# A change to a kernel

A Trainium2 kernel in raw Bass. Each change is traced through the code before it is run; then its result is given, and at the end why.

## The inputs

From the reference program:

~~~python
D_MODEL = 1024
BATCH = 1
SEQ = 512
DEPTH = 1
N_HEADS = 8
HEAD_DIM = 64
ATTN_WIDTH = N_HEADS * HEAD_DIM
MOBA_BLOCK = 256
MOBA_TOPK = 3
Q_CHUNK = 128
POOL_WINDOWS = (2, 4, 8, 16)
N_POOL_GROUPS = len(POOL_WINDOWS)
POOL_WIDTH = D_MODEL // 2
POOL_GROUP_IN = POOL_WIDTH // N_POOL_GROUPS
POOL_GROUP_OUT = D_MODEL // N_POOL_GROUPS
N_BRANCHES = 2
IN_PROJ_WIDTH = 3 * ATTN_WIDTH + POOL_WIDTH + N_BRANCHES * D_MODEL
N_EXPERT_GROUPS = 4
EXPERTS_PER_GROUP = 8
N_EXPERTS = N_EXPERT_GROUPS * EXPERTS_PER_GROUP
TOP_K_INNER = 2
EXPERT_HIDDEN = 256
N_ADA = 6
EPS = 1e-6
kernel_name = "hybrid_moba_pool_hiermoe_adaln"
_drawn_inputs = setup_inputs
def setup_inputs(seed: int = 0) -> dict:
    key = jax.random.key(seed)
    ks = jax.random.split(key, 24)
    f32 = jnp.float32
    L, D = DEPTH, D_MODEL
    def nrm(k, shape, s):
        return jax.random.normal(k, shape, f32) * s
    return {
        "x": nrm(ks[0], (BATCH, SEQ, D), 1.0),
        "c": nrm(ks[1], (BATCH, D), 1.0),
        "w_ada": nrm(ks[2], (L, D, N_ADA * D), 0.5 * D ** -0.5),
        "b_ada": nrm(ks[3], (L, N_ADA * D), 0.01),
        "norm1": 1.0 + nrm(ks[4], (L, D), 0.05),
        "w_in": nrm(ks[5], (L, D, IN_PROJ_WIDTH), D ** -0.5),
        "q_norm": 1.0 + nrm(ks[6], (L, HEAD_DIM), 0.05),
        "k_norm": 1.0 + nrm(ks[7], (L, HEAD_DIM), 0.05),
        "w_attn_up": nrm(ks[8], (L, ATTN_WIDTH, D), ATTN_WIDTH ** -0.5),
        "w_pool": nrm(ks[9], (L, N_POOL_GROUPS, POOL_GROUP_IN, POOL_GROUP_OUT), POOL_GROUP_IN ** -0.5),
        "pool_scale": 1.0 + nrm(ks[10], (L, D), 0.1),
        "w_out": nrm(ks[11], (L, D, D), D ** -0.5),
        "norm2": 1.0 + nrm(ks[12], (L, D), 0.05),
        "w_router_g": nrm(ks[13], (L, D, N_EXPERT_GROUPS), D ** -0.5),
        "b_router_g": nrm(ks[14], (L, N_EXPERT_GROUPS), 0.01),
        "w_router_e": nrm(ks[15], (L, D, N_EXPERTS), D ** -0.5),
        "b_router_e": nrm(ks[16], (L, N_EXPERTS), 0.01),
        "w1": nrm(ks[17], (L, N_EXPERT_GROUPS, EXPERTS_PER_GROUP, D, EXPERT_HIDDEN), D ** -0.5),
        "w3": nrm(ks[18], (L, N_EXPERT_GROUPS, EXPERTS_PER_GROUP, D, EXPERT_HIDDEN), D ** -0.5),
        "w2": nrm(ks[19], (L, N_EXPERT_GROUPS, EXPERTS_PER_GROUP, EXPERT_HIDDEN, D), EXPERT_HIDDEN ** -0.5),
    }
def setup_inputs(seed=0):
    import zlib
    import numpy as np
    out = dict(_drawn_inputs(seed))
    spreads = {}
    factors = {'b_ada': 4.5,
     'norm1': 5.324,
     'q_norm': 8.0,
     'k_norm': 8.0,
     'pool_scale': 3.319,
     'norm2': 3.939,
     'b_router_g': 8.0,
     'b_router_e': 8.0}
    for name, (base, spread) in spreads.items():
        noise = np.random.default_rng([zlib.crc32(name.encode()), seed]).standard_normal(out[name].shape)
        drawn = base * np.exp(spread * noise) if base else spread * noise
        out[name] = __import__('jax').numpy.asarray(drawn.astype(out[name].dtype))
    for name, factor in factors.items():
        out[name] = (out[name] * factor).astype(out[name].dtype)
    return out
~~~

## The kernel

This version passes the check below. Parts that the changes do not touch are left out, as marked.

~~~python
from contextlib import ExitStack
import concourse.bass as bass
from concourse import mybir
F32 = mybir.dt.float32
F32R = mybir.dt.float32r
BF16 = mybir.dt.bfloat16
I32 = mybir.dt.int32
ALU = mybir.AluOpType
ACT = mybir.ActivationFunctionType
AX = mybir.AxisListType
P = 128
T, D = 512, 1024
TT, KT = T // P, D // P
HEADS, HD = 8, 64
AW = HEADS * HD
HP = AW // P
PW = D // 2
WINDOWS = (2, 4, 8, 16)
NG, EPG = 4, 8
E = NG * EPG
F = 256
FT = F // P
SLOTS = 64
PAIRS = E // 2
MAXB = 2 * T // SLOTS
EPS = 1e-6
NEG = -1e30
# ... lines 28 to 33 stand in the diff
def hybrid_trunk(nc, x, c, w_ada, b_ada, norm1, w_in, q_norm, k_norm, w_attn_up, w_pool, pool_scale, w_out,
                 norm2, w_router_g, b_router_g, w_router_e, b_router_e, w1, w3, w2, out):
    x_v = x.rearrange("b (t p) d -> (b t) p d", p=P)
    out_v = out.rearrange("b (t p) d -> (b t) p d", p=P)
    ada_v = w_ada.rearrange("l (p k) n -> (l p) k n", k=KT)
    bada_v = b_ada.rearrange("l (j p k) -> (l p) j k", k=KT, p=P)
    win_v = w_in.rearrange("l (k p) n -> (l p) k n", p=P)
    wup_v = w_attn_up.rearrange("l (k p) n -> (l p) k n", p=P)
    wout_v = w_out.rearrange("l (k p) n -> (l p) k n", p=P)
    w1_v = w1.rearrange("l g e (p k) f -> (l g e) p (k f)", k=KT)
    w3_v = w3.rearrange("l g e (p k) f -> (l g e) p (k f)", k=KT)
    w2_v = w2.rearrange("l g e (p k) n -> (l g e) p (k n)", k=FT)
    xn2_d = nc.dram_tensor("xn2_scratch", (T, D), F32).ap()
    mod_d = nc.dram_tensor("mod_scratch", (2, D), F32).ap()
    y_d = nc.dram_tensor("y_scratch", (2 * T, D), F32).ap()
    y2_d = nc.dram_tensor("y_overflow", (2 * T, D), F32).ap()
    ctx = ExitStack()
    with ctx:
        def sb(name, shape, dt=F32):
            return ctx.enter_context(nc.sbuf_tensor(name, shape, dt))
        def sem(name):
            return ctx.enter_context(nc.semaphore(name))
        bank = ctx.enter_context(nc.psum_tensor("bank", [P, 8, CH], F32))
        xs = sb("xs", [P, TT, D])
# ... lines 58 to 60 left out
        late = sb("late", [P, 2 * 6144])
# ... lines 62 to 65 left out
        ROUTE = 3 * TT * E + 4 * E + 2 * TT
# ... lines 67 to 76 left out
        wr = sb("wr", [P, KT, NG + E])
        br = sb("br", [1, NG + E])
# ... lines 79 to 91 left out
        gidx = sb("gidx", [P, PAIRS], I32)
        sidx = sb("sidx", [P, PAIRS], I32)
        slotv = sb("slotv", [P, PAIRS, 4])
# ... lines 95 to 131 left out
        AR = arena[:, :]
        OU = late[:, 0:8192]
        MG = late[:, 8192:12288]
        mergedT = MG.rearrange("p (k t) -> p k t", k=KT)
        slot = [carve(AR, 0, 4096), OU[:, 0:4096], OU[:, 4096:8192], carve(AR, 4096, 4096),
                carve(AR, 18432, 4096)]
        qT = carve(AR, 8192, HP, T)
        kT = carve(AR, 10240, HP, T)
        vt = carve(AR, 12288, TT, AW)
        pT = carve(AR, 14336, 4, T)
        attnT = carve(AR, 16384, HP, T)
        sg = carve(AR, 18432, KT, T)
        qn = carve(AR, 22528, 2, AW)
        PT = carve(AR, 22528, 2, 2, TT, P)
        pw = sg[:, 2:4, :].rearrange("p a (b n) -> p (a b) n", b=2)
        ptmp = [sg[:, 4, :], sg[:, 5, :]]
        zeros = sg[:, 6, :]
        rows = [acc[:, v, 0:CH] for v in range(2)]
        sqbuf = probs[:, 0, 0, :]
        xn = MG.rearrange("p (t d) -> p t d", t=TT)
        xn2 = hT[:, :, :].rearrange("p a b -> p (a b)").rearrange("p (t d) -> p t d", t=TT)
        h2T = probs[:, :, :, :].rearrange("p a b c -> p (a b c)").rearrange("p (u k t) -> p u k t", u=2, k=KT)
# ... lines 154 to 159 stand in the diff
        xg = [HT[:, 0:D], HT[:, D:2 * D]]
        xgT = [carve(HT, 3072, KT, P), carve(HT, 2048, KT, P)]
        xg_of = lambda q: PR[:, D:2 * D] if q == 1 else xg[q % 2]
        xgT_of = lambda q: carve(PR, 0, KT, P) if q == 0 else xgT[q % 2]
        place0 = carve(g1b[:, :], 0, TT, 2, SLOTS)
        place = []
        for qs, starts in zip(IDX_GROUPS, ([g1b[:, 512 + 128 * t:] for t in range(TT)],
                                           [HT[:, 128 * t:] for t in range(TT)],
                                           [acc[:, 1, :], HT[:, 3072:], g1b[:, :], PR[:, 0:]])):
            e_ = 2 * len(qs)
            place.append([b[:, 0:e_ * SLOTS // 2].bitcast(BF16).rearrange("p (e s) -> p e s", e=e_) for b in starts])
        c32 = carve(PR, 1024, KT, 32)
        vecs = PR[0:32, 1280:1280 + P]
        halves = xv[:, 6:8]
        mod_rows = route[:, 0:CH]
        mod_cols = cols[:, 10:12, :]
        absb = carve(PR, 0, 2, CH)
        hs = [carve(g1b[:, :], 768, F), carve(g1b[:, :], 512, F)]
        hidT = carve(g1b[:, :], 0, 2, FT, P)
        th = carve(g1b[:, :], 0, 2, FT, SLOTS)
        sl = carve(g1b[:, :], 256, 2, FT, SLOTS)
        hid = carve(g1b[:, :], 512, 2, FT, SLOTS)
        iota_s = iotas[:, 0:SLOTS]
        iota_e = iotas[:, 64:64 + E]
        iota_g = iotas[:, 96:96 + NG]
        iota_b = iotas[:, 100:100 + MAXB]
        ring = [AR[:, 6144 * s:6144 * (s + 1)] for s in range(4)] + [late[:, 0:6144], late[:, 6144:12288]]
# ... lines 187 to 190 left out
        yg = carve(AR, 12288, TT, 2, D)
        yHL = nc.alloc_sbuf_tensor_at("y_parts", [P, LAST, 2, D], F32R, offset=arena_at + 4 * 20480)
        spreadT = nc.alloc_sbuf_tensor_at("slot_to_token", [P, LAST, TT, P], F32R, offset=hT_at + 4 * 1024)
# ... lines 194 to 212 left out
        em, eq1, maskf, rm = (work(TT, E) for _ in range(4))
        maskm = work(TT * E // 2).bitcast(BF16).rearrange("p (t e) -> p t e", t=TT)
        sums = work(TT * PAIRS * 2).bitcast(BF16).rearrange("p (t q c) -> p t q c", t=TT, q=PAIRS)
        tokg = work(PAIRS)
        work = worker(route[:, :], ROUTE)
        oh1, oh2, rk = (work(TT, E) for _ in range(3))
        cnt = work(E)
        nx = [work(E) for _ in range(3)]
        xsum = st[:, 0:2 * MAXB].rearrange("p (h b) -> p h b", h=2)
        posf = work(2, TT)
        xcmp = carve(wr[:, :, :].rearrange("p k n -> p (k n)"), 0, E // 2, MAXB)
        xem = wr[:, :, :].rearrange("p k n -> p (k n)")[:, 0:TT * E].rearrange("p (t e) -> p t e", t=TT)
# ... lines 225 to 317 left out
        w13_loaded = [sem(f"w13_loaded{i}") for i in range(RING)]
# ... lines 319 to 332 left out
        y_done = sem("y_done")
        y_drained = sem("y_drained")
        y_stored = [sem(f"y_stored{i}") for i in range(3)]
        yg_loaded = [sem(f"yg_loaded{i}") for i in range(TT)]
# ... lines 337 to 368 left out
        out_ready = sem("out_ready")
# ... lines 370 to 375 left out
        def overflow_blocks(eng, n, body, before=None, after=None):
# ... lines 377 to 383 left out
        def all_pairs(step, before_last=None, near_end=None):
            for q in range(PAIRS):
                if q == PAIRS - RING // 2 and before_last:
                    before_last()
                if q == PAIRS - 1 and near_end:
                    near_end()
# ... lines 390 to 407 left out
        def _(sp):
            sp.dma_start(cols[:, C_, :], c.rearrange("b (p k) -> (b p) k", k=KT)).then_inc(c_loaded, 16)
            for n, k in enumerate(CHUNKS):
                if n == 1:
                    for t in range(TT):
                        sp.dma_start(xs[:, t, :], x_v[t]).then_inc(x_loaded[t], 16)
                if n >= 4:
                    before = [m for m in range(n) if SLOT[m] == SLOT[n]]
                    old = CHUNKS[before[-1]] if before else None
                    if old is None:
                        pass
                    elif old[0] == "in":
# ... lines 420 to 422 left out
                        elif units <= U_P:
# ... lines 424 to 426 left out
                    elif old in ADA_NOW:
# ... lines 428 to 438 left out
                elif k[0] == "in":
                    src = win_v[:, :, CH * k[1]:CH * (k[1] + 1)]
                    dst = slot[SLOT[n]].rearrange("p (k n) -> p k n", k=KT)
                elif k[0] == "up":
                    src = wup_v
                    dst = slot[SLOT[n]].rearrange("p (k n) -> p k n", k=HP)
                else:
                    src = wout_v[:, :, CH * k[1]:CH * (k[1] + 1)]
                    dst = slot[SLOT[n]].rearrange("p (k n) -> p k n", k=KT)
                sp.dma_start(dst, src).then_inc(slot_loaded[SLOT[n]], 16)
            sp.wait_ge(side_drained, len(SIDE))
            def load13(e, s):
                sp.dma_start(w13[s][:, 0].rearrange("p k f -> p (k f)"), w1_v[e]).then_inc(w13_loaded[s], 16)
                sp.dma_start(w13[s][:, 1].rearrange("p k f -> p (k f)"), w3_v[e]).then_inc(w13_loaded[s], 16)
            def load13_half(e, s, half):
                n = KT * F // 2
                for w, src in enumerate((w1_v, w3_v)):
                    dst = w13[s][:, w].rearrange("p k f -> p (k f)")[:, n * half:n * (half + 1)]
                    sp.dma_start(dst, src[e][:, n * half:n * (half + 1)]).then_inc(
                        w13_loaded[s] if half else w13_first[s // 2], 16)
            def load2(e, fts=range(FT)):
                s = e % RING2
                if s < RING2 - 1:
                    if s < RING:
                        dst = ring[s][:, 0:2 * D] if s == 1 else ring[s][:, 4096:4096 + 2 * D]
                    else:
                        dst = extra[:, 0:2 * D]
                    sp.dma_start(dst, w2_v[e]).then_inc(w2_loaded[s], 16)
# ... lines 467 to 477 stand in the diff
                    load2(e + j)
            load13(0, 0)
            load2(0)
            load13(3, 3)
            load2(3)
            sp.wait_ge(yo_done, TT)
            load13(1, 1)
            load13(4, 4)
            load2(6)
            load2(7, range(1))
            for t in range(TT):
                if t == TT - 1:
                    sp.wait_ge(yo_done, 2 * TT)
                    load2(1)
                sp.wait_ge(xn2_ready, t + 1)
                sp.dma_start(xn2_d[P * t:P * (t + 1), :], xn2[:, t, :]).then_inc(xn2_stored, 16)
            load13(2, 2)
            load2(2)
            load2(4)
            load13(5, 5)
            load2(5)
            for q in range(2):
                for half in range(2):
                    sp.wait_ge(*((ab_done, q + 1) if half else (ab_half, q + 1)))
                    for s in (2 * q, 2 * q + 1):
                        load13_half(RING + s, s, half)
# ... lines 504 to 511 stand in the diff
                                 (w3_v, w13[0][:, 1].rearrange("p k f -> p (k f)")),
                                 (w2_v, ring[0][:, 4096:4096 + 2 * D])):
# ... lines 514 to 523 stand in the diff
                             ysb[1].unsqueeze(1).broadcast_to([P, 2 * T // P, D])).then_inc(y2_zeroed, 16)
            def overflow_rows():
                sp.wait_ge(x_all_stored, 1)
                for t in range(TT):
                    sp.dma_start(yg[:, t], y2_d[2 * P * t:2 * P * (t + 1), :].rearrange("(p j) d -> p j d", j=2)
                                 ).then_inc(y2_loaded, 16)
# ... lines 530 to 536 stand in the diff
            for n in range(2 * TT):
                t, w = n % TT, slice(CH * (n // TT), CH * (n // TT + 1))
                sp.wait_ge(out_ready, n + 1)
                sp.dma_start(out_v[t][:, w], xs[:, t, w]).then_inc(out_stored, 16)
            sp.wait_ge(out_stored, 16 * 2 * TT)
        @block.tensor
        def _(pe):
            mm = nc.tensor.matmul
            def chunk_here(k):
                pe.wait_ge(slot_loaded[slot_of(k)], 16 * turn_of(k))
            def x_transposes(ks, t):
                for k in ks:
                    last = nc.tensor.transpose(bank[:, k, P * t:P * (t + 1)],
                                               xn[:, t, P * k:P * (k + 1)], ident[:, :])
                last.then_inc(xT_ready, 1)
            def unit_half(u, h):
                ch = IN[u // 4]
                w = slot[slot_of(ch)].rearrange("p (k n) -> p k n", k=KT)
                if h == 0:
                    if u >= U_P:
                        pe.wait_ge(wL_ready, u - U_P + 1)
                    elif u == 0:
                        chunk_here(ch)
# ... lines 560 to 562 left out
                for k in range(4 * h, 4 * h + 4):
# ... lines 564 to 573 left out
                    elif u < U_P:
# ... lines 575 to 631 left out
            def side(*k):
# ... lines 633 to 636 left out
                elif n == FIRST_A + 1:
                    pe.wait_ge(attn_drained, STEPS)
                elif n > 0:
# ... lines 640 to 644 left out
                elif k[0] == "B":
# ... lines 646 to 651 left out
                elif k[0] == "cols":
# ... lines 653 to 669 left out
            def ada_rows(v, part_half):
                n = 2 * v + part_half
                w = slot[n].rearrange("p (k n) -> p k n", k=4)
                for kk in range(4):
                    if n == 3 and kk == 0:
                        pe.wait_ge(first_half_loaded, 16)
                    elif n < 3 or kk == 2:
# ... lines 677 to 739 left out
            def project(t, h):
# ... lines 741 to 743 left out
                ts = slice(P * t, P * (t + 1))
                for k in range(KT):
                    if t == 0:
                        pe.wait_ge(oL_ready, KT * h + k + 1)
                    mm(bank[:, n % 2, :], mH[:, k, ts], w_out_high(h, k), start=k == 0, stop=False)
                    mm(bank[:, n % 2, :], mH[:, k, ts], oL[:, h, k, :], start=False, stop=False)
                    last = mm(bank[:, n % 2, :], mL[:, k, ts], w_out_high(h, k), start=False, stop=k == KT - 1)
# ... lines 751 to 767 left out
            def project_first():
# ... lines 769 to 774 left out
                for t in range(2):
                    ts = slice(P * t, P * (t + 1))
# ... lines 777 to 779 left out
                    mm(bank[:, t, :], mH[:, KT - 1, ts], w_out_high(0, KT - 1), start=False, stop=False)
                    for k in range(KT):
                        if t == 0:
                            pe.wait_ge(mL_ready, k + 1)
                        mm(bank[:, t, :], mL[:, k, ts], w_out_high(0, k), start=False, stop=False)
# ... lines 785 to 814 left out
            def slot_sums(g, pairs=None):
                pe.wait_ge(place_ready, g + 1)
                for q in pairs or IDX_GROUPS[g]:
# ... lines 818 to 822 left out
                    if q >= STORED:
                        i = q - STORED
# ... lines 825 to 840 left out
            def gather_transposes(q):
                pe.wait_ge(xg_loaded[q % 2], 16 * ((q + 1) // 2))
                pe.wait_ge(xgT_ready, X0 + q)
                pe.wait_ge(xgT_act, q)
                for k in range(KT):
                    last = nc.tensor.transpose(bank[:, k // 4, P * (k % 4):P * (k % 4 + 1)],
                                               xg_of(q)[:, P * k:P * (k + 1)], ident[:, :])
                last.then_inc(xt_ready, 1)
            def gate_up(q):
                slots = [(2 * q + x) % RING for x in range(2)]
                if q in (RING // 2, RING // 2 + 1):
                    pe.wait_ge(w13_first[q - RING // 2], 64)
                for s in slots:
                    pe.wait_ge(w13_loaded[s], 32 * (2 * q // RING + 1))
                if q >= 1:
                    pe.wait_ge(xgT_ready, X0 + q + 1)
                    pe.wait_ge(xgT_act, q + 1)
                if q >= 2:
                    pe.wait_ge(hs_ready, q - 1)
                for k in range(KT):
                    if q == 0 and k == KT // 2:
                        first_rows(range(KT // 2, KT))
                        pe.wait_ge(xgT_act, 1)
                    if q == 0 and k < KT // 2:
                        pe.wait_ge(xgT_ready, k + 1)
                    for x, s in enumerate(slots):
                        last = mm(bank[SLOTS * x:SLOTS * (x + 1), 2 + q % 2, :].rearrange("p (w f) -> p w f", w=2),
                                  xgT_of(q)[:, k, SLOTS * x:SLOTS * (x + 1)], w13[s][:, :, k, :],
                                  start=k == 0, stop=k == KT - 1)
                    if q < 2 and k == KT // 2 - 1:
                        last.then_inc(ab_half, 1)
                    if q == 0 and k == KT - 3:
                        gather_transposes(1)
                    if q == 0 and k == KT - 2:
                        slot_sums(1)
# ... lines 876 to 882 stand in the diff
                pe.wait_ge(hs_ready, q + 1)
                if q >= 2:
                    pe.wait_ge(hid_ready, q - 1)
                for ft in range(FT):
# ... lines 887 to 893 stand in the diff
                slots2 = [(2 * q + x) % RING2 for x in range(2)]
                for s in slots2:
                    pe.wait_ge(w2_loaded[s], (16 if s < RING2 - 1 else 32) * (2 * q // RING2 + 1))
                if q >= 1:
                    pe.wait_ge(y_drained, q)
                for h in range(2):
                    for ft in range(FT):
                        for x, s in enumerate(slots2):
                            last = mm(bank[SLOTS * x:SLOTS * (x + 1), 6 + h, :],
                                      hidT[:, q % 2, ft, SLOTS * x:SLOTS * (x + 1)],
# ... lines 904 to 920 stand in the diff
            counts = []
            keep_warm(1, 5)
            pe.wait_ge(place0_ready, 1)
            first_rows(range(2))
# ... lines 925 to 936 stand in the diff
                pe.wait_ge(yL_ready, 2 + h)
                for n in range(TT * h, TT * (h + 1)):
                    spread(PAIRS - 1, n)
            def overflow(b):
                pe.wait_ge(x_place, b + 1)
                for n in range(2 * TT):
                    mm(bank[0:SLOTS, 0, 0:2], xplace[:, n, :], tokc[:, n % TT, :],
                       start=n == 0, stop=n == 2 * TT - 1)
                for n in range(TT, 2 * TT):
                    last = mm(bank[0:SLOTS, 0, 2:3], xplace[:, n, :], onesb[:, 0:1],
                              start=n == TT, stop=n == 2 * TT - 1)
                last.then_inc(x_idx_psum, 1)
                pe.wait_ge(x_rows, 16 * b + 16)
                for k in range(KT):
                    last = nc.tensor.transpose(bank[:, k // 4, P * (k % 4):P * (k % 4 + 1)],
                                               xg[0][:, P * k:P * (k + 1)], ident[:, :])
                last.then_inc(x_rowsT, 1)
                pe.wait_ge(x_in, b + 1)
                pe.wait_ge(x_loaded_w, 48 * b + 48)
                for k in range(KT):
                    r = slice(SLOTS * (k % 2), SLOTS * (k % 2 + 1))
                    last = mm(bank[r, 2, :].rearrange("p (w f) -> p w f", w=2), xgT[0][:, k, 0:SLOTS],
# ... lines 959 to 974 left out
        def _(act):
# ... lines 976 to 986 left out
            for t in range(TT):
                act.wait_ge(x_loaded[t], 16)
                sc.activation(xn[:, t, :], xs[:, t, :], ACT.Square, accum_out=st[:, t:t + 1]).then_inc(x_sq, 1)
# ... lines 990 to 1032 left out
            for u in range(UNITS):
# ... lines 1034 to 1036 left out
                if u in (1, U_V - 1):
# ... lines 1038 to 1042 left out
                    for k in range(KT):
                        if c_ == 2 and k < KT - 1:
                            act.wait_ge(cH_used, k + 1)
                        elif c_ == 2:
# ... lines 1047 to 1068 left out
                elif u < U_P:
                    sc.copy(vt[:, u - U_V, :], bank[:, u % 2, :]).then_inc(unit_drained_act, 1)
                elif u < U_GP:
# ... lines 1072 to 1107 left out
            def square(t):
# ... lines 1109 to 1111 left out
                sc.activation(xn2[:, t, :], xs[:, t, :], ACT.Square,
# ... lines 1113 to 1134 left out
            def modulate_gathered(q):
                if q >= 1:
                    act.wait_ge(xt_ready, q + 1)
                if q >= 2:
                    act.wait_ge(ab_done, q - 1)
                for k in range(KT // 2, KT):
                    if q == 0 and k == KT - 4:
                        act.wait_ge(x0_done, 3)
                    if q == 0 and k == KT - 2:
                        act.wait_ge(xt_ready, 1)
                    src = bank[:, 1, P * (k % 4):P * (k % 4 + 1)] if q else first_bank(k)
                    last = sc.activation(xgT_of(q)[:, k, :], src, ACT.Identity,
                                         bias=ab2[:, 1, k:k + 1], scale=ab2[:, 0, k:k + 1])
                last.then_inc(xgT_act, 1)
            def hidden_tanh(q):
                act.wait_ge(ab_done, q + 1)
                if q >= 2:
                    act.wait_ge(hT_done, q - 1)
                sc.activation(hs[q % 2], bank[:, 2 + q % 2, 0:F], ACT.Tanh, scale=0.5).then_inc(th_ready, 1)
            def hidden_copy(q):
                act.wait_ge(hT_done, q + 1)
                if q >= 2:
                    act.wait_ge(y_done, q - 1)
                sc.copy(hidT[:, q % 2].rearrange("p f s -> p (f s)"),
                        bank[:, 4 + q % 2, 0:FT * P]).then_inc(hid_ready, 1)
# ... lines 1160 to 1170 stand in the diff
                sc.copy(yHL[:, i, 0, w], ysb[(STORED + i) % 3][:, w]).then_inc(yH_ready, 1)
            counts = []
            def near_end():
                counts.append(overflow_count(act))
                for h in range(2):
                    y_high(0, h)
            act.wait_ge(yo_drained, 2 * TT)
# ... lines 1178 to 1184 stand in the diff
                act.wait_ge(x_ab, b + 1)
                sc.copy(absb[:, 0, :], bank[:, 2, :]).then_inc(x_ab_drained, 1)
                act.wait_ge(x_st, b + 1)
                sc.activation(th[:, 0].rearrange("p f s -> p (f s)"), bank[:, 4, 0:FT * SLOTS],
                              ACT.Tanh, scale=0.5).then_inc(x_th, 1)
            overflow_blocks(act, counts[0], overflow)
        @block.vector
        def _(dve):
            v = nc.vector
            count = [0]
            def link(ins):
                count[0] += 1
                ins.then_inc(chain, 1)
                dve.wait_ge(chain, count[0])
            def ada(i, steps=range(4)):
                k = ADA[i]
                part, half = k[1], k[2]
                b = {2: 0, 3: 1, 4: 0, 5: 1}[part]
                w = slot[slot_of(k)].rearrange("p (k n) -> p k n", k=4)
                if steps[0] == 0:
                    dve.wait_ge(slot_loaded[slot_of(k)], 16 * turn_of(k))
                    if half == 0 and part == 4:
                        dve.wait_ge(side_done, 2)
                    if half == 0 and part == 5:
# ... lines 1209 to 1232 left out
            for t in range(TT):
                v.tensor_scalar(xn[:, t, :], xs[:, t, :], st[:, 12 + t:13 + t], None, ALU.mult).then_inc(xn_ready, 1)
            dve.wait_ge(small_loaded, 16 * SMALL)
            link(v.tensor_scalar(qkg[:, 0:1], qkg[:, 0:1], HD ** -0.5, None, ALU.mult))
            def norm_cols(src, nrow, dst, jb_scale, jb_shift, done):
                link(v.tensor_tensor(dst[:, 1, :], src[:, 8:16], cols[:, BA + jb_shift, :], ALU.add))
                link(v.tensor_tensor(dst[:, 0, :], src[:, 0:8], cols[:, BA + jb_scale, :], ALU.add))
                v.scalar_tensor_tensor(out=dst[:, 0, :], in0=dst[:, 0, :], scalar=1.0, in1=cols[:, nrow, :],
                                       op0=ALU.add, op1=ALU.mult).then_inc(done, 1)
# ... lines 1242 to 1308 left out
            def side(*k):
# ... lines 1310 to 1316 left out
                elif k[0] == "cols":
                    r = slice(64 * k[1], 64 * (k[1] + 1))
                    v.tensor_copy(mod_rows[r], bank[r, b, :]).then_inc(side_drained, 1)
                elif k[0] == "B":
# ... lines 1321 to 1405 left out
            def residual(t, h):
# ... lines 1407 to 1413 left out
                v.tensor_tensor(xs[:, t, w], tmp, xs[:, t, w], ALU.add).then_inc(yo_drained, 1)
# ... lines 1415 to 1425 left out
            for t in range(TT + 1):
# ... lines 1427 to 1430 left out
                if t < TT:
# ... lines 1432 to 1435 left out
                    v.tensor_scalar(xn2[:, t, :].rearrange("q (k p) -> q p k", k=KT),
                                    xs[:, t, :].rearrange("q (p k) -> q p k", k=KT), st[:, 44 + t:45 + t], None,
# ... lines 1438 to 1441 left out
            S4, S32 = [P, TT, NG], [P, TT, E]
            lg = bank[:, 6, 0:TT * 36].rearrange("p (t n) -> p t n", t=TT)
            gl, el = lg[:, :, 0:NG], lg[:, :, NG:NG + E]
# ... lines 1445 to 1458 left out
            first_max(em, best1, E, iota_e, S32, eq1, score1, oh1)
# ... lines 1460 to 1462 left out
            first_max(em, best2, E, iota_e, S32, eq1, score1, oh2)
# ... lines 1464 to 1466 left out
            v.tensor_copy(sums[:, :, :, 0:2], tokb[:, :, :].unsqueeze(2).broadcast_to([P, TT, PAIRS, 2]))
            link(v.tensor_tensor(maskf, oh1, oh2, ALU.add))
            dve.wait_ge(rank_ready, 1)
            ranks = bank[:, 7, 0:TT * E].rearrange("p (t e) -> p t e", t=TT)
            link(v.scalar_tensor_tensor(out=rm.rearrange("p t e -> p (t e)"), in0=bank[:, 7, 0:TT * E],
# ... lines 1472 to 1476 left out
            def one_hot(g, ts):
                qs = IDX_GROUPS[g]
                es, n = slice(2 * qs[0], 2 * qs[-1] + 2), 2 * len(qs)
                for t in ts:
# ... lines 1481 to 1498 left out
            def weights_of_last():
                es, S = slice(2 * STORED, E), [P, TT, 2 * LAST]
# ... lines 1501 to 1507 left out
            def weights_by_slot():
# ... lines 1509 to 1514 left out
                v.tensor_copy(toks, tokg[:, STORED:PAIRS])
# ... lines 1516 to 1519 left out
            def modulate_gathered(q):
                if q >= 1:
                    dve.wait_ge(xt_ready, q + 1)
                if q >= 2:
                    dve.wait_ge(ab_done, q - 1)
                for k in range(KT // 2):
                    if q == 0 and k % 2 == 0:
                        dve.wait_ge(x0_done, k // 2 + 1)
                    src = bank[:, k // 4, P * (k % 4):P * (k % 4 + 1)] if q else first_bank(k)
                    last = v.tensor_scalar(xgT_of(q)[:, k, :], src,
                                           ab2[:, 0, k:k + 1], ab2[:, 1, k:k + 1], ALU.mult, ALU.add)
                    if q == 0 or k == KT // 2 - 1:
                        last.then_inc(xgT_ready, 1)
# ... lines 1533 to 1539 left out
            def drain_y(q):
                dve.wait_ge(y_done, q + 1)
                if q >= 3:
                    dve.wait_ge(y_stored[q % 3], 16 * (q // 3))
                for h in range(2):
                    w = slice(CH * h, CH * (h + 1))
                    last = v.tensor_tensor(ysb[q % 3][:, w], bank[:, 6 + h, :], g2b[:, w], ALU.mult)
                last.then_inc(y_drained, 1)
            def drain_last(i, halves_=range(2)):
                q = STORED + i
                dve.wait_ge(y_stored[q % 3], 16 * (q // 3))
                for h in halves_:
                    w = slice(CH * h, CH * (h + 1))
                    if q == PAIRS - 1 and h == 0:
# ... lines 1554 to 1562 left out
            def y_low(i, h):
                w = slice(CH * h, CH * (h + 1))
                dve.wait_ge(yH_ready, 2 * i + h + 1)
                last = v.tensor_tensor(yHL[:, i, 1, w], ysb[(STORED + i) % 3][:, w], yHL[:, i, 0, w].bitcast(F32),
                                       ALU.subtract)
                if i == 1 or h == 1:
                    last.then_inc(yL_ready, 1)
            def add_stored(t):
                for j in range(2):
                    last = v.scalar_tensor_tensor(out=xs[:, t, :], in0=yg[:, t, j, :], scalar=cw[:, j, t:t + 1],
                                                  in1=xs[:, t, :], op0=ALU.mult, op1=ALU.add)
                    link(last)
                return last
            counts = []
            def near_end():
                counts.append(overflow_count(dve))
                dve.wait_ge(tok_iota, 1)
                for i in range(LAST):
                    last = v.tensor_scalar(spreadT[:, i].rearrange("p t q -> p (t q)"), iota_t, toks[:, i:i + 1], None,
                                           ALU.is_equal)
                last.then_inc(spreadT_ready, 1)
            def step(q):
                if q == 1:
# ... lines 1586 to 1598 stand in the diff
            link(v.tensor_reduce(gsum, gexp, AX.X, ALU.add))
            link(v.reciprocal(gsum, gsum))
            dve.wait_ge(exp_out, 2)
            link(v.tensor_scalar(best1, edif, 1.0, None, ALU.add))
            link(v.reciprocal(best1, best1))
            link(v.tensor_tensor(cw[:, 0, :], best1, gsum, ALU.mult))
            link(v.tensor_tensor(cw[:, 1, :], cw[:, 0, :], edif, ALU.mult))
            weights_of_last()
            dve.wait_ge(xt_ready, 1)
            dve.wait_ge(xn2_stored, 16 * TT)
            one_hot(1, range(TT))
            modulate_gathered(1)
            indices(1)
            one_hot(2, range(1, 3))
            dve.wait_ge(ab_done, 1)
            one_hot(2, range(3, TT))
            def overflow_counts():
                link(v.tensor_scalar(nx[0], cnt, float(SLOTS), None, ALU.is_gt))
                for m in range(2, T // SLOTS):
                    link(v.scalar_tensor_tensor(out=nx[0], in0=cnt, scalar=float(SLOTS * m), in1=nx[0],
                                                op0=ALU.is_gt, op1=ALU.add))
                link(v.tensor_copy(nx[1], nx[0]))
                cur, s = 1, 1
                while s < E:
                    nxt = 3 - cur
                    v.tensor_copy(nx[nxt][:, 0:s], nx[cur][:, 0:s])
                    link(v.tensor_tensor(nx[nxt][:, s:E], nx[cur][:, s:E], nx[cur][:, 0:E - s], ALU.add))
                    cur, s = nxt, 2 * s
                incl = nx[cur]
                for h in range(2):
                    half = incl[:, E // 2 * h:E // 2 * (h + 1)]
                    S = [P, E // 2, MAXB]
# ... lines 1631 to 1633 left out
                link(v.tensor_scalar(xsum[:, 0, :], xsum[:, 0, :], float(E - 1), None, ALU.min))
                v.tensor_copy(xtab[:, 0:MAXB], xsum[:, 0, :])
                link(v.tensor_copy(xtab[:, MAXB:MAXB + 1], incl[:, E - 1:E]))
                v.tensor_scalar(xbase[:, :], cnt[:, 0:1], 0.0, float(E * SLOTS - 1), ALU.mult,
                                ALU.add).then_inc(xtab_ready, 1)
                dve.wait_ge(xtab_ready, 1)
                link(v.tensor_tensor(cnt, incl, nx[0], ALU.subtract))
                link(v.tensor_scalar(cnt, cnt, float(SLOTS), float((E - 1) * SLOTS), ALU.mult, ALU.add))
                link(v.tensor_scalar(nx[cur], iota_e, -float(SLOTS), float(E * SLOTS), ALU.mult, ALU.add))
                e64 = nx[cur]
                link(v.tensor_tensor(cnt, cnt, e64, ALU.subtract))
                link(v.tensor_scalar(xem, rk, float(SLOTS), None, ALU.is_ge))
                link(v.tensor_tensor(xem, xem, cnt.unsqueeze(1).broadcast_to(S32), ALU.mult))
                link(v.tensor_tensor(rk, rk, e64.unsqueeze(1).broadcast_to(S32), ALU.add))
                link(v.tensor_tensor(rk, rk, xem, ALU.add))
                for j, oh in enumerate((oh1, oh2)):
                    link(v.tensor_tensor(xem, rk, oh, ALU.mult))
                    link(v.tensor_reduce(posf[:, j, :], xem, AX.X, ALU.add))
            all_pairs(step, overflow_counts, near_end)
            for h in range(2):
                drain_last(1, range(h, h + 1))
            for h in range(2):
# ... lines 1656 to 1666 stand in the diff
                dve.wait_ge(x_steps, 8 * b + 1)
                v.tensor_tensor(xplace, bc(xrel[:, :], [P, 2 * TT, SLOTS], 2),
                                iota_s.unsqueeze(1).broadcast_to([P, 2 * TT, SLOTS]), ALU.is_equal).then_inc(x_place, 1)
                v.tensor_scalar(xbase[:, :], xbase[:, :], float(SLOTS), None, ALU.add).then_inc(x_steps, 1)
                dve.wait_ge(x_steps, 8 * b + 2)
                dve.wait_ge(x_idx_psum, b + 1)
                r = slice(0, SLOTS)
                v.tensor_copy(xv[r, 0:3], bank[r, 0, 0:3]).then_inc(x_steps, 1)
                dve.wait_ge(x_steps, 8 * b + 3)
                v.tensor_tensor(xv[r, 3:4], xv[r, 0:1], xv[r, 1:2], ALU.add).then_inc(x_steps, 1)
                dve.wait_ge(x_steps, 8 * b + 4)
                v.tensor_scalar(xv[r, 4:5], xv[r, 3:4], 0.0, float(OUT_OF_BOUNDS), ALU.is_equal,
                                ALU.mult).then_inc(x_steps, 1)
                dve.wait_ge(x_steps, 8 * b + 5)
                v.scalar_tensor_tensor(out=xv[r, 5:6], in0=xv[r, 4:5], scalar=-1.0, in1=xv[r, 3:4], op0=ALU.add,
                                       op1=ALU.add).then_inc(x_steps, 1)
                dve.wait_ge(x_steps, 8 * b + 6)
                v.tensor_copy(gidxx[r, :], xv[r, 5:6]).then_inc(x_steps, 1)
                v.scalar_tensor_tensor(out=sidxx[r, :], in0=xv[r, 5:6], scalar=2.0, in1=xv[r, 2:3], op0=ALU.mult,
                                       op1=ALU.add).then_inc(x_steps, 1)
                dve.wait_ge(x_steps, 8 * b + 8)
                v.tensor_copy(xv[r, 6:7], xv[r, 5:6]).then_inc(x_idx, 1)
# ... lines 1689 to 1710 left out
            def overflow_rows():
                dve.wait_ge(out_ready, 2 * TT)
                dve.wait_ge(y2_loaded, 16 * TT)
                for t in range(TT):
                    add_stored(t)
# ... lines 1716 to 1718 left out
        def _(pool):
# ... lines 1720 to 1757 left out
            g.iota(iota_e, pattern=[[-1, E]], base=E, **kw)
# ... lines 1759 to 1769 left out
            pool.dma_start(wr[:, :, NG:NG + E], w_router_e.rearrange("l (p k) n -> (l p) k n", k=KT)).then_inc(late_loaded, 16)
            pool.dma_start(br[:, 0:NG], b_router_g).then_inc(late_loaded, 16)
            pool.dma_start(br[:, NG:NG + E], b_router_e).then_inc(late_loaded, 16)
# ... lines 1773 to 1792 left out
            pool.dma_start(y_d.rearrange("(p n) (h d) -> p (n h) d", p=P, h=2),
# ... lines 1794 to 1812 left out
            def gather(dst, ix, done):
                pool.indirect_dma_start(out=dst, out_offset=None, in_=xn2_d,
                                        in_offset=bass.IndirectOffsetOnAxis(ap=ix, axis=0),
                                        bounds_check=T - 1, oob_is_err=False).then_inc(done, 16)
            def scatter(src, ix, done, table=y_d):
                pool.indirect_dma_start(out=table, out_offset=bass.IndirectOffsetOnAxis(ap=ix, axis=0), in_=src,
                                        in_offset=None, bounds_check=2 * T - 1, oob_is_err=False).then_inc(done, 16)
            pool.wait_ge(xn2_stored, 16 * TT)
            for q in range(1, STORED + 5):
# ... lines 1822 to 1827 left out
                if q < PAIRS:
# ... lines 1829 to 1834 left out
                if q == PAIRS - 1:
                    pool.wait_ge(xt_ready, PAIRS - 1)
# ... lines 1837 to 1870 left out
~~~

## The check

Each version is built for the chip and then run in the instruction-level simulator with its race detector on. The run must end, and the outputs must be finite and agree with the reference within bounds. A version can fail by a data race, a semaphore race, a deadlock, NaN or inf, wrong values, a read of memory that it has not written, or a refusal by the build. The simulator fills memory that was never written with NaN and refuses most reads of bytes that still belong to an earlier tile.

## Change 1, to the kernel above

~~~diff
--- before.py
+++ after.py
@@ -28,6 +28,8 @@
 CH = 512
 RING = 6
 RING2 = 8
+MIDDLE = 14
+TAIL = E - 4
 OUT_OF_BOUNDS = 4096
 LAST = 2
 STORED = PAIRS - LAST
@@ -154,6 +156,8 @@
         IDX_GROUPS = [range(0, 2), range(2, 4), range(4, PAIRS)]
         idx_bank = lambda g: bank[:, (4, 5, 7)[g], 192:]
         LASTW = TT * PAIRS
+        EARLY_ROWS = range(TT)
+        SPREAD_BANK = [2, 4, 0, 1, 3, 5, 6, 7]
         first_bank = lambda k: bank[:, (0, 1, 3, 6)[k // 2], P * (k % 2):P * (k % 2 + 1)]
         HT = hT[:, :, :].rearrange("p a b -> p (a b)")
         PR = probs[:, :, :, :].rearrange("p a b c -> p (a b c)")
@@ -467,11 +471,10 @@
                 else:
                     for ft in fts:
                         sp.dma_start(w2s[s][ft], w2_v[e][:, D * ft:D * (ft + 1)]).then_inc(w2_loaded[s], 16)
-            def load_pair(e):
+            def load13_pair(e):
                 sp.wait_ge(ab_done, e // 2 + 1 - RING // 2)
                 for j in range(2):
                     load13(e + j, (e + j) % RING)
-                load2_pair(e)
             def load2_pair(e):
                 sp.wait_ge(y_done, e // 2 + 1 - RING2 // 2)
                 for j in range(2):
@@ -504,8 +507,18 @@
             sp.wait_ge(idx_psum, len(IDX_GROUPS))
             load2(7, range(1, FT))
             load2_pair(RING2)
-            for e in range(RING + 4, E, 2):
-                load_pair(e)
+            for e in range(RING + 4, MIDDLE, 2):
+                load13_pair(e)
+                load2_pair(e)
+            for e in range(MIDDLE, TAIL, 2):
+                load13_pair(e)
+                if e > MIDDLE:
+                    load2_pair(e - 2)
+            load2_pair(TAIL - 2)
+            for e in range(TAIL, E, 2):
+                load13_pair(e)
+                if e < E - 2:
+                    load2_pair(e)
             def overflow(b):
                 e = sp.value_load(xtab[0:1, bass.ds(b, 1)], min_val=0, max_val=E - 1)
                 for src, dst in ((w1_v, w13[0][:, 0].rearrange("p k f -> p (k f)")),
@@ -514,10 +527,10 @@
                     sp.dma_start(dst, src[bass.ds(e, 1)].rearrange("o p n -> (o p) n")).then_inc(x_loaded_w, 16)
                 sp.wait_ge(x_y, b + 1)
                 sp.sem_inc(x_turns, 1)
-            def rows_of(table, done):
-                for t in range(TT):
-                    sp.dma_start(yg[:, t], table[2 * P * t:2 * P * (t + 1), :].rearrange("(p j) d -> p j d", j=2)
-                                 ).then_inc(done[t], 16)
+            def rows_of(ts):
+                for t in ts:
+                    sp.dma_start(yg[:, t], y_d[2 * P * t:2 * P * (t + 1), :].rearrange("(p j) d -> p j d", j=2)
+                                 ).then_inc(yg_loaded[t], 16)
             def overflow_zeros():
                 sp.wait_ge(x_zeros, 1)
                 sp.dma_start(y2_d.rearrange("(p n) d -> p n d", p=P),
@@ -530,7 +543,8 @@
                 sp.wait_ge(x_added, TT)
             for i in range(3):
                 sp.wait_ge(y_stored[i], 16 * len(range(i, STORED, 3)))
-            rows_of(y_d, yg_loaded)
+            rows_of(range(TT))
+            load2_pair(E - 2)
             n_over = overflow_count(sp)
             sp.wait_ge(y_done, PAIRS)
             overflow_blocks(sp, n_over, overflow, overflow_zeros, overflow_rows)
@@ -876,7 +890,7 @@
                     if q == 1 and k >= KT - 3:
                         n = 4 * (k - KT + 3)
                         slot_sums(2, IDX_GROUPS[2][n:n + 4])
-                    if q >= 1 and k == (KT - 1 if q == 1 else 3):
+                    if 1 <= q < END and k == (KT - 1 if q == 1 else 3):
                         hidden_transposes(q - 1)
                 last.then_inc(ab_done, 1)
             def hidden_transposes(q):
@@ -887,7 +901,7 @@
                     last = nc.tensor.transpose(bank[:, 4 + q % 2, P * ft:P * (ft + 1)], hs[q % 2][:, ft:F:FT],
                                                ident[:, :])
                 last.then_inc(hT_done, 1)
-            def down(q):
+            def down(q, between=None):
                 pe.wait_ge(hid_ready, q + 1)
                 if q == 0:
                     pe.wait_ge(sidx_ready, len(IDX_GROUPS))
@@ -904,17 +918,25 @@
                                       w2s[s][ft][:, CH * h:CH * (h + 1)], start=ft == 0, stop=ft == FT - 1)
                     if h == 0 and q == PAIRS - 1:
                         last.then_inc(y_half, 1)
+                    if h == 0 and between is not None:
+                        hidden_transposes(between)
                 last.then_inc(y_done, 1)
+            END = PAIRS - 2
             def step(q):
                 gate_up(q)
-                if 1 <= q < PAIRS - 1:
+                if 1 <= q < END:
                     gather_transposes(q + 1)
-                if q >= 1:
-                    down(q - 1)
+                    down(q - 1, q if q == END - 1 else None)
+                if q == END - 1:
+                    gather_transposes(PAIRS - 1)
+                    down(q)
+                if q == END:
+                    hidden_transposes(q)
+                    down(q)
             def spread(q, n):
                 i, t, w = q - STORED, n % TT, slice(CH * (n // TT), CH * (n // TT + 1))
                 for part in range(2):
-                    last = mm(bank[:, n, :], spreadT[:, i, t, :], yHL[:, i, part, w],
+                    last = mm(bank[:, SPREAD_BANK[n], :], spreadT[:, i, t, :], yHL[:, i, part, w],
                               start=i == 0 and part == 0, stop=i == LAST - 1 and part == 1)
                 if i == LAST - 1:
                     last.then_inc(spread_done, 1)
@@ -925,12 +947,14 @@
             slot_sums(0)
             first_rows(range(2, KT // 2))
             all_pairs(step, near_end=lambda: counts.append(overflow_count(pe)))
-            hidden_transposes(PAIRS - 1)
-            down(PAIRS - 1)
             pe.wait_ge(spreadT_ready, 1)
             pe.wait_ge(yL_ready, 1)
-            for n in range(6):
+            for n in range(4):
                 spread(STORED, n)
+            hidden_transposes(PAIRS - 1)
+            spread(STORED, 4)
+            down(PAIRS - 1)
+            spread(STORED, 5)
             for h in range(2):
                 pe.wait_ge(y_last, h + 1)
                 spread(STORED, 6 + h)
@@ -1160,11 +1184,17 @@
             def step(q):
                 if q == 0:
                     modulate_gathered(1)
-                else:
+                elif q < PAIRS - 2:
                     hidden_copy(q - 1)
                 hidden_tanh(q)
-                if 1 <= q < PAIRS - 1:
+                if 1 <= q < PAIRS - 2:
                     modulate_gathered(q + 1)
+                if q == PAIRS - 3:
+                    hidden_copy(q)
+                    modulate_gathered(PAIRS - 1)
+                if q == PAIRS - 2:
+                    hidden_copy(q)
+                    near_end()
             def y_high(i, h):
                 w = slice(CH * h, CH * (h + 1))
                 act.wait_ge(*((y_drained, STORED + 1) if i == 0 else (y_last, h + 1)))
@@ -1178,7 +1208,6 @@
             modulate_gathered(0)
             all_pairs(step)
             hidden_copy(PAIRS - 1)
-            near_end()
             for h in range(2):
                 y_high(1, h)
             def overflow(b):
@@ -1586,13 +1615,20 @@
                     indices(2)
                     weights_by_slot()
                 hidden(q)
-                if q == PAIRS - 1:
+                if 1 <= q < PAIRS - 2:
+                    modulate_gathered(q + 1)
+                    drain_y(q - 1)
+                if q == PAIRS - 3:
+                    modulate_gathered(PAIRS - 1)
+                    drain_y(q)
+                if q == PAIRS - 2:
                     drain_last(0)
                     for h in range(2):
                         y_low(0, h)
-                if 1 <= q < PAIRS - 1:
-                    modulate_gathered(q + 1)
-                    drain_y(q - 1)
+                if q == PAIRS - 1:
+                    for t in EARLY_ROWS:
+                        dve.wait_ge(yg_loaded[t], 16)
+                        add_stored(t)
             modulate_gathered(0)
             one_hot(2, range(1))
             dve.wait_ge(exp_out, 1)
@@ -1656,11 +1692,11 @@
                 y_low(1, h)
             for n in range(2 * TT):
                 t, w = n % TT, slice(CH * (n // TT), CH * (n // TT + 1))
-                if n < TT:
+                if n < TT and t > EARLY_ROWS[-1]:
                     dve.wait_ge(yg_loaded[t], 16)
                     add_stored(t)
                 dve.wait_ge(spread_done, n + 1)
-                v.tensor_tensor(xs[:, t, w], bank[:, n, :], xs[:, t, w], ALU.add).then_inc(out_ready, 1)
+                v.tensor_tensor(xs[:, t, w], bank[:, SPREAD_BANK[n], :], xs[:, t, w], ALU.add).then_inc(out_ready, 1)
             def overflow(b):
                 v.tensor_scalar(xrel[:, :], posf.rearrange("p j t -> p (j t)"), xbase[:, :], None,
                                 ALU.subtract).then_inc(x_steps, 1)
~~~

### Trace

1. The hunks in order.
 - Constants `MIDDLE` = 14, `TAIL` = 28.
 - `EARLY_ROWS` = 0..3; `SPREAD_BANK` maps n to banks 2,4,0,1,3,5,6,7.
 - SP: `load_pair` is split. The w1/w3 loads run ahead of the w2 loads; `w13_loaded` and `w2_loaded` are involved.
 - SP: `rows_of` takes t values, reads `y_d` and increments `yg_loaded[t]`. `load2_pair(30)` moves behind it.
 - PE: `gate_up` makes hidden transposes only for q < END = 14; `down` gains `between`; `step` is reordered.
 - PE tail: spreads of pair 14 begin before `down(15)`, in permuted banks.
 - ACT: `hidden_copy(13)` and `modulate_gathered(15)` move into step 13; `hidden_copy(14)` and `near_end` into step 14.
 - DVE: `modulate_gathered(15)` and `drain_y(13)` move into step 13, `drain_last(0)` and `y_low(0,·)` into step 14, `add_stored` into step 15. The final loop reads the permuted banks.

2. Is every expert loaded once, in slot order? PAIRS = 16, STORED = 14, RING = 6, RING2 = 8. After `load2_pair(8)`, e = 10 and 12 load both kinds. e = 14 loads only w1/w3. e = 16..26 load w1/w3 of e and w2 of 14..24, then comes `load2_pair(26)`. e = 28 loads both, e = 30 only w1/w3, and w2 of 30 comes last. Nothing is missing or doubled, and each slot keeps its order, so PE's thresholds hold: for pair 15, `w2_loaded[6]` 16*4 = 64 and `w2_loaded[7]` 32*4 = 128.

3. Can SP block itself? e = 16 waits `ab_done` 6, then `load2_pair(14)` waits `y_done` 4. PE needs expert 14's w2 only at `down(7)`, after `gate_up(8)`. At e = 26 the waits are `ab_done` 11 and `y_done` 9, then `y_done` 10 for w2 of 26. e = 28 waits `ab_done` 12 and `y_done` 11; e = 30 waits `ab_done` 13, which is `gate_up(12)`. All are behind the consumer of the new data.

4. Does the late `load2_pair(30)` form a cycle? SP first waits for `y_stored` of pairs 0..13. Those need `drain_y(13)`, hence `down(13)`, whose weights (26, 27) are already loaded. `down(14)` uses w2 of 28, 29, also loaded. Only `down(15)` needs the late load. The Pool scatter lines are left out. The printed `for q in range(1, STORED + 5)` with gathers only below PAIRS is unchanged.

5. PE step 13 by hand. `gate_up(13)` performs `hidden_transposes(12)` at k = 3. Then `gather_transposes(14)`, then `down(12, 13)`: `hid_ready` 13, `y_drained` 12. Between halves `hidden_transposes(13)` waits `hs_ready` 14 and `hid_ready` 12. ACT at that point runs `hidden_copy(12)`, which needs `hT_done` 13 (issued in `gate_up(13)`) and `y_done` 11, then `hidden_tanh(13)`. DVE runs `hidden(13)` first in its step. No waiting circle exists.

6. Next, `gather_transposes(15)` waits `xgT_ready` X0+15 and `xgT_act` 15. Both come from `modulate_gathered(14)`, which ACT and DVE issue before anything of pair 15. That wait also clears banks 0 and 1. `xg_loaded[1]` must reach 128; the gather of row set 15 follows Pool's earlier turns.

7. `down(13)` waits `hid_ready` 14 and `y_drained` 13. ACT order is copy(12), tanh(13), modulate(14), copy(13), modulate(15). copy(13) needs `hT_done` 14, given inside `down(12)`, and `y_done` 12. DVE order is hidden(13), modulate(14), drain_y(12), modulate(15), drain_y(13). drain_y(12) needs `y_done` 13; modulate(15) needs `xt_ready` 16 and `ab_done` 14. All of them precede `down(13)` on PE, so it can run.

8. Step 14. `gate_up(14)` writes bank 2 with `hs_ready` 13 seen, and needs modulate(14). `hidden_transposes(14)` waits `hs_ready` 15 and `hid_ready` 13 and writes bank 4. ACT runs tanh(14) and then copy(14) on `hT_done` 15. `down(14)` waits `hid_ready` 15 and `y_drained` 14, from drain_y(13). DVE's `drain_last(0)` follows, with `y_stored[2]` at 64 (pairs 2,5,8,11). ACT's `y_high(0,·)` waits `y_drained` 15 and `y_low(0,h)` waits `yH_ready` h+1. Part of `drain_last` is left out, but `y_drained` 15 was already required by `down(15)` and `y_high`. ACT's `overflow_count` now runs at step 14; the table is written by DVE before its step 13.

9. Does the earlier `yHL[:,0]` write hit live weights? It covers arena floats 20480..22528, inside ring 3 (18432..24576), whose tenants are experts 27's w13 and w2. `y_drained` 15 lies after `down(14)`, so after `gate_up(13)` and `down(13)`. Experts 28..31 use w13 rings 4,5,0,1. `yg` covers 12288..20480, rings 2 and 3; `y_stored` through pair 13 precedes its load. Closed.

10. Spread banks. n = 0, bank 2: last held `gate_up(14)`; PE has seen `hs_ready` 15. n = 1, bank 4: transposes of pair 14, copied, `hid_ready` 15 seen in `down(14)`. n = 2,3, banks 0,1: transposes of pair 15; `gate_up(15)` waited X0+16 and `xgT_act` 16. n = 4, bank 3: `gate_up(15)`'s output; `hidden_transposes(15)` before it waits `hs_ready` 16, which follows tanh(15). n = 5, bank 5: the transposes of pair 15 are copied before `hid_ready` 16, seen by `down(15)`. n = 6,7 wait `y_last`. No reader is left in any bank.

11. Does anything clear a partial sum? `down(15)` writes banks 6 and 7 only, and `hidden_transposes(15)` writes bank 5 before n = 5 opens there. The PSUM page of the Trainium skill says `first_mm` clears only the bank holding the output, so banks 0..4 keep their sums. Pair 15 adds with `start` false in the same mapped bank, and DVE reads through the same map after `spread_done` n+1.

12. `spreadT` sits at hT floats 1024..2048, the bytes of `xg[1]`. Its writer, DVE `near_end` at q = 15, runs after modulate(15) has waited `xt_ready` 16. The transposes of that buffer are then complete.

13. Can `add_stored` in step 15 stall the tail? It waits `yg_loaded[t]`, needing scatter 13 and the row loads, neither of which waits for pair 15. `hidden(15)` comes first on DVE, so PE can go on. `drain_last(1)` follows. Each `add_stored` uses `link`, ordering the writes of `xs` before the final adds. `t > EARLY_ROWS[-1]` is never true, so no row is added twice.

14. ACT's last steps: tanh(15) needs `ab_done` 16 and `hT_done` 14, copy(15) needs `hT_done` 16 and `y_done` 14, then `y_high(1,h)` on `y_last`. The helpers are closures called only after they are defined.

15. No fault was found. The riskiest new access is the spread into banks 3 and 5 around the last down projection, closed by `pe.wait_ge(hs_ready, q + 1)` and by `pe.wait_ge(hid_ready, q + 1)`. The residual risk lies in the omitted Pool lines. The forecast is a pass.

Verdict before the run: it passes the check (chance of passing: 85 in 100).

### Result

The version passed the check. It also gave the right result on a Trainium2 chip.

## Why change 1 passed

A near version failed with a data race:

~~~text
RaceCondition: Single-core race (core 0)
WRITE(late) without proper synchronization with prior op WRITE(late) that updates w2_loaded4 to 32, but this WRITE only waited on w2_loaded4 >= 16. Both are SDMA packets (numbered per (queue, engine) ring, over the whole run, in the order their producers registered them): prior is packets on HWDGE queue of SP (qSPDynamicHW) engines 0,1,2,3,4,5,6,7,8,9,10,11,12,13,14,15 (#82 on engine 0); current is packets on HWDGE queue of SP (qSPDynamicHW) engines 0,1,2,3,4,5,6,7,8,9,10,11,12,13,14,15 (#88 on engine 0): same ring (engine 0), but no packet from #82 up to (not including) #88 carries DMB or WB, [cut]
[cut]
~~~

From that version to this one:

~~~diff
--- before.py
+++ after.py
@@ -513,5 +513,6 @@
             for e in range(MIDDLE, TAIL, 2):
                 load13_pair(e)
-                load2_pair(e - 2)
+                if e > MIDDLE:
+                    load2_pair(e - 2)
             load2_pair(TAIL - 2)
             for e in range(TAIL, E, 2):
~~~

The easiest place to break was the hand-over between the two SP loops. The first loop calls `load2_pair(e)` for e = 10 and 12, so experts 12 and 13 already have their w2. The second starts at `MIDDLE` = 14 and loads w2 one pair behind; `if e > MIDDLE:` skips `load2_pair(12)`.

The near version lacks that guard and loads experts 12 and 13 twice. Expert 12 uses slot 12 % 8 = 4, in `late`. Expert 4 brings `w2_loaded[4]` to 16 and expert 12 to 32. The repeat waits only `y_done` 3, met by `down(2)`, which had waited for 16. Nothing orders it behind the write that raises the semaphore to 32, and the message says exactly that. The Trainium skill's DMA page agrees: two DMAs on one queue are not ordered; only the completion semaphore orders them. The repeat would also make 48, the value `down(10)` awaits for expert 20, reachable early (not run).

With the guard, each reload of a slot waits on the `y_done` of its last reader. The other moves hold too: each bank in `SPREAD_BANK` is free under waits such as `hs_ready` 16 for bank 3 and `hid_ready` 16 for bank 5, and w2 of 30 and 31 is needed only by `down(15)`.

The trace in hindsight. Step 2 decided it: it ran the split loops by hand and found nothing "missing or doubled", which is where the near version fails. The recounted thresholds hold: 64 and 128 for pair 15's w2, `ab_done` 13 for e = 30, `y_stored[2]` 64. Steps 9 to 11 close the early spreads. Steps 4 and 6 rest partly on left-out Pool lines, and step 8 on left-out parts of `drain_last` and `overflow_count`; the pass settles those doubts for the simulator, and the chip run gave the right result.

To carry over. When a load loop is split so that one stream trails the other by an iteration, list the indices loaded at each boundary: each must occur once, since a repeated load can pass its reader-based wait while the first is still in flight.
